# A change to a kernel

A Trainium2 kernel in raw Bass. Each change is traced through the code before it is run; then its result is given, and at the end why.

## The inputs

From the reference program:

~~~python
D_MODEL = 1024
BATCH = 1
SEQ = 128
DEPTH = 2
DEC_BATCH = 1
DEC_SEQ = 256
PAST_LEN = 128
GRID_W = 64
HEAD_DIM = 64
MIX_WIDTH = D_MODEL
NA_HEADS = MIX_WIDTH // (4 * HEAD_DIM)
GQA_Q_HEADS = MIX_WIDTH // (2 * HEAD_DIM)
GQA_KV_HEADS = GQA_Q_HEADS // 4
GQA_GROUP = GQA_Q_HEADS // GQA_KV_HEADS
FNET_CH = 64
FNET_GROUPS = MIX_WIDTH // (4 * FNET_CH)
NA_WIDTH = NA_HEADS * HEAD_DIM
GQA_WIDTH = GQA_Q_HEADS * HEAD_DIM
KV_WIDTH = GQA_KV_HEADS * HEAD_DIM
FNET_WIDTH = FNET_GROUPS * FNET_CH
IN_SPLITS = (NA_WIDTH, 2 * NA_WIDTH, 3 * NA_WIDTH, 3 * NA_WIDTH + GQA_WIDTH,
             3 * NA_WIDTH + GQA_WIDTH + KV_WIDTH, 3 * NA_WIDTH + GQA_WIDTH + 2 * KV_WIDTH)
IN_WIDTH = IN_SPLITS[-1] + FNET_WIDTH
NA_WIN_H = 8
NA_WIN_W = 16
Q_BLOCK = 128
ROPE_THETA = 10000.0
PEER_HEADS = 8
PEER_NKEYS = 128
PEER_EXPERTS = PEER_NKEYS * PEER_NKEYS
PEER_TOPK = 16
PEER_QDIM = 256
PEER_QHALF = PEER_QDIM // 2
PEER_TOK_BLOCK = 128
ALPHA = (2 * DEPTH) ** 0.25
def setup_inputs(seed: int = 0) -> dict:
    key = jax.random.key(seed)
    ks = jax.random.split(key, 28)
    f32 = jnp.float32
    nrm = lambda k, shape, s: jax.random.normal(k, shape, f32) * s
    L, D = DEPTH, D_MODEL
    return {
        "x_prompt": nrm(ks[0], (BATCH, SEQ, D), 1.0),
        "x_sample": nrm(ks[1], (DEC_BATCH, DEC_SEQ, D), 1.0),
        "c": nrm(ks[2], (DEC_BATCH, D), 1.0),
        "cache_na_k": nrm(ks[3], (DEC_BATCH, L, PAST_LEN, NA_HEADS, HEAD_DIM), 1.0),
        "cache_na_v": nrm(ks[4], (DEC_BATCH, L, PAST_LEN, NA_HEADS, HEAD_DIM), 1.0),
        "cache_gqa_k": nrm(ks[5], (DEC_BATCH, L, PAST_LEN, GQA_KV_HEADS, HEAD_DIM), 1.0),
        "cache_gqa_v": nrm(ks[6], (DEC_BATCH, L, PAST_LEN, GQA_KV_HEADS, HEAD_DIM), 1.0),
        "c_ctx": nrm(ks[7], (D,), 1.0),
        "w_in": nrm(ks[8], (L, D, IN_WIDTH), D ** -0.5),
        "q_gain": 1.0 + nrm(ks[9], (L, HEAD_DIM), 0.02),
        "k_gain": 1.0 + nrm(ks[10], (L, HEAD_DIM), 0.02),
        "na_rpb": nrm(ks[11], (L, NA_HEADS, 2 * NA_WIN_H - 1, 2 * NA_WIN_W - 1), 0.1),
        "w_fourier": nrm(ks[12], (L, FNET_GROUPS, FNET_CH, FNET_CH), FNET_CH ** -0.5),
        "w_out": nrm(ks[13], (L, MIX_WIDTH, D), BETA * MIX_WIDTH ** -0.5),
        "w_mod": nrm(ks[14], (L, D, 6 * D), D ** -0.5),
        "b_mod": nrm(ks[15], (L, 6 * D), 0.02),
        "ln1_g": 1.0 + nrm(ks[16], (L, D), 0.02),
        "ln1_b": nrm(ks[17], (L, D), 0.02),
        "ln2_g": 1.0 + nrm(ks[18], (L, D), 0.02),
        "ln2_b": nrm(ks[19], (L, D), 0.02),
        "peer_wq": nrm(ks[20], (L, D, PEER_HEADS * PEER_QDIM), D ** -0.5),
        "peer_subkeys": nrm(ks[21], (L, PEER_HEADS, 2, PEER_NKEYS, PEER_QHALF), PEER_QHALF ** -0.5),
        "peer_u": nrm(ks[22], (L, PEER_EXPERTS, D), D ** -0.5),
        "peer_v": nrm(ks[23], (L, PEER_EXPERTS, D), BETA),
    }
def setup_inputs(seed=0):
    import zlib
    import numpy as np
    out = dict(_drawn_inputs(seed))
    spreads = {}
    factors = {'q_gain': 8.0, 'na_rpb': 5.12}
    for name, (base, spread) in spreads.items():
        noise = np.random.default_rng([zlib.crc32(name.encode()), seed]).standard_normal(out[name].shape)
        drawn = base * np.exp(spread * noise) if base else spread * noise
        out[name] = __import__('jax').numpy.asarray(drawn.astype(out[name].dtype))
    for name, factor in factors.items():
        out[name] = (out[name] * factor).astype(out[name].dtype)
    return out
~~~

## The kernel

This version passes the check below. Parts that the changes do not touch are left out, as marked.

~~~python
from contextlib import ExitStack
import concourse.bass as bass
from concourse import mybir
F32 = mybir.dt.float32
BF16 = mybir.dt.bfloat16
U32 = mybir.dt.uint32
ALU = mybir.AluOpType
ACT = mybir.ActivationFunctionType
AX = mybir.AxisListType
P = 128
DEPTH = 2
D = 1024
NC = D // P
HD = 64
NA_H, Q_H, KV_H = 4, 8, 2
NA_Q, NA_K, NA_V, G_Q = 0, 256, 512, 768
G_K, G_V, FN = 1280, 1408, 1536
IN_W = 1792
RMS_HEADS = Q_H + KV_H
GRID_W = 64
EXPERTS = 16384
R_H, TOPK, KEYS = 8, 16, 128
PER_TOKEN = R_H * TOPK
ALPHA = (2 * DEPTH) ** 0.25
LN_EPS, RMS_EPS = 1e-5, 1e-6
SCALE = HD ** -0.5
LOWEST = -3.0e38
QUADRANT = 32
GROUPS_OF_PE = P // QUADRANT
TW = 256
WSLOTS = 3
G = 4
RING = 2 * G
GROUPS = PER_TOKEN // G
MIXES = [(0, 0), (0, 1), (1, 0), (1, 1)]
BLOCKS = [[0], [1, 2], [3], [4, 5]]
PART_SH1, PART_SC1, PART_G1, PART_SH2, PART_SC2, PART_G2 = range(6)
UNITS = 6
def modulation_steps(l, part):
    return [("mod", l, part, t) for t in range(D // TW + 1)]
def attention_steps(m):
    return [("att", m, n) for n in range(UNITS * len(BLOCKS[m]) + 2)]
def mix_start(m):
    qs = BLOCKS[m]
    return [("xT", q) for q in qs] + [("proj", m, n) for n in range(IN_W // TW)] + [("norm", q) for q in qs]
def mix_middle(m):
    l, latent = MIXES[m]
    qs = BLOCKS[m]
    steps = [("bias", l)] if latent else [("kvout", qs[0])]
    steps += [("qkT", q) for q in qs]
    att = attention_steps(m)
    for n in range(3):
        steps += att[2 * n:2 * n + 2] + [("four", m, n)]
    return steps + att[6:] + [("oT", q) for q in qs]
def mix_end(m):
    qs = BLOCKS[m]
    steps = [("gate", m)] + [("outp", m, n) for n in range(D // TW)]
    return steps + [("ln1", q, n) for q in qs for n in range(2)] + [("h2", q, n) for q in qs for n in range(2)]
def query_steps(m):
    q = BLOCKS[m][0]
    steps = []
    for n in range(R_H + 1):
        steps.append(("wq", m, n))
        if n and n % 2 == 0:
            steps += [("top", q, n // 2 - 1), ("pick", q, n // 2 - 1)]
    return steps + [("pick", q, 4), ("pick", q, 5)]
def route_steps(q):
    return [s for n in range(4) for s in (("top", q, n), ("pick", q, n))] + [("pick", q, 4), ("pick", q, 5)]
COST = {"mod": (4, 4), "bias": (2, 2), "xT": (3, 3), "proj": (4, 7), "norm": (4, 6), "qkT": (2, 2), "att": (2, 5),
        "four": (1, 2), "kvout": (0, 0), "oT": (1, 1), "gate": (3, 3), "outp": (4, 7), "ln1": (4, 4), "h2": (3, 3),
        "wq": (4, 8), "top": (4, 4), "pick": (5, 5), "ln2": (4, 4)}
TURNS = GROUPS + 2
def cost(step):
    by_mix = step[0] in ("proj", "att", "outp", "wq", "four")
    return COST[step[0]][by_mix and len(BLOCKS[step[1]]) - 1]
def beside(q, steps, ahead=0, behind=0):
    out, at, passed = [], 0, 0
    whole = sum(cost(s) for s in steps)
    for step in steps:
        until = ahead + (TURNS - ahead - behind) * passed // max(whole, 1)
        if until > at:
            out.append(("gather", q, at, until))
            at = until
        out.append(step)
        passed += cost(step)
    return out + [("gather", q, at, TURNS)]
def laid_between(steps, fill):
    out = []
    for n, step in enumerate(steps):
        out += [step] + fill[n:n + 1]
    return out + fill[len(steps):]
def build_schedule():
    def mod(part):
        return modulation_steps(0, part)
    fill = mod(PART_G1) + mod(PART_SH2) + mod(PART_SC2)
    middle = mix_middle(0)
    s = mod(PART_SH1) + mod(PART_SC1) + mix_start(0) + fill[:1]
    s += laid_between(middle, fill[1:len(middle) - 1])
    fill = fill[len(middle) - 1:]
    end = mix_end(0)
    ln1 = end.index(("ln1", 0, 0))
    s += end[:ln1 + 1] + fill + end[ln1 + 1:]
    tail = query_steps(0)
    g2 = mod(PART_G2)
    s += tail[:-2] + g2[:1] + tail[-2:-1] + g2[1:3] + tail[-1:] + g2[3:]
    s += beside(0, mix_start(1) + mix_middle(1) + mix_end(1) + query_steps(1), 0, 3)
    mods = [t for part in range(6) for t in modulation_steps(1, part)]
    s += beside(1, [("ln2", 0, 0), ("ln2", 0, 1)] + route_steps(2) + mods + mix_start(2), 2)
    s += beside(2, [("ln2", 1, 0), ("ln2", 1, 1)] + mix_middle(2) + mix_end(2) + query_steps(2), 2, 3)
    s += beside(3, [("ln2", 2, 0), ("ln2", 2, 1)] + mix_start(3) + mix_middle(3) + mix_end(3) + query_steps(3), 2, 3)
    s += beside(4, [("ln2", 3, 0), ("ln2", 3, 1)] + route_steps(5), 2, 3)
    s += beside(5, [("ln2", 4, 0), ("ln2", 4, 1)], 2) + [("ln2", 5, 0), ("ln2", 5, 1)]
    return s
SCHEDULE = build_schedule()
def units_of(m, n):
    units = [(q, u) for q in BLOCKS[m] for u in range(UNITS)]
    return [units[k] if 0 <= k < len(units) else None for k in (n - 2, n - 1, n)]
def rounds_of(step):
    kind, a = step[0], step[1:]
    if kind == "mod":
        l, part, t = a
        return ([("MR",) + a] if t < D // TW else []) + ([("MC", l, part, t - 1)] if t else [])
    if kind == "xT":
        return [("X", a[0])]
    if kind == "proj":
        return [("J",) + a]
    if kind == "qkT":
        return [("T0", a[0]), ("T1", a[0])]
    if kind == "att":
        return [(name,) + unit for name, unit in zip(("O", "PT", "A"), units_of(*a)) if unit]
    if kind == "four":
        m, part = a
        qs = BLOCKS[m]
        return ([("FY", q) for q in qs], [("FF", m)], [("FO", q) for q in qs])[part]
    if kind == "oT":
        return [("OT", a[0])]
    if kind == "gate":
        return [("G", BLOCKS[a[0]][0], 1)]
    if kind == "outp":
        return [("Z", q) for q in BLOCKS[a[0]]] if a[1] == 0 else []
    if kind == "h2":
        return [(("X2", "H2")[a[1]], a[0])]
    if kind == "wq":
        m, n = a
        return ([("WQ", m, n)] if n < R_H else []) + ([("SC", m, n - 1)] if n else [])
    if kind == "ln2" and a[1] == 0:
        return [("G", a[0], 2)]
    return []
ROUNDS = [r for s in SCHEDULE for r in rounds_of(s)]
PAIRS = 3
ROUND = {r: n for n, r in enumerate(ROUNDS)}
BY_DVE = {"MC", "O", "Z"}
BY_TILE = {"MR", "J", "Z", "SC"}
def numbered(kinds, keys):
    return {k: n + 1 for n, k in enumerate(k for s in SCHEDULE if s[0] in kinds for k in keys(s))}
def counted(rounds):
    return {r: n + 1 for n, r in enumerate(rounds)}
DRAINED_BY_DVE = counted(r for r in ROUNDS if r[0] in BY_DVE)
DRAINED_BY_ACT = counted(r for r in ROUNDS if r[0] not in BY_DVE)
FILLED = counted(r for r in ROUNDS if r[0] not in BY_TILE)
LN = numbered(("ln1", "ln2"), lambda s: [(s[1], 1 if s[0] == "ln1" else 2)] if s[2] else [])
NORM = numbered(("norm",), lambda s: [s[1]])
ROOTS = numbered(("norm", "ln1", "ln2"), lambda s: [] if s[0] != "norm" and s[2] else [(s[0], s[1])])
UNIT = numbered(("att",), lambda s: [unit for unit in units_of(s[1], s[2])[2:] if unit])
ROUTE = numbered(("pick",), lambda s: [s[1]] if s[2] == 5 else [])
GATE = numbered(("gate", "ln2"), lambda s: [(BLOCKS[s[1]][0], 1)] if s[0] == "gate" else [] if s[2] else [(s[1], 2)])
TILES = numbered(("mod", "proj", "outp", "wq"),
                 lambda s: [] if s[0] == "mod" and s[3] == D // TW or s[0] == "wq" and s[2] == R_H else [s])
def ln_before(step):
    return sum(s[0] in ("ln1", "ln2") and s[2] == 1 for s in SCHEDULE[:SCHEDULE.index(step)])
def routes_before(step):
    return sum(s[0] == "pick" and s[2] == 5 for s in SCHEDULE[:SCHEDULE.index(step)])
def mix_of(q):
    return next(m for m in range(4) if q in BLOCKS[m])
def place_in_mix(q):
    return q - BLOCKS[mix_of(q)][0]
def width(m):
    return P * len(BLOCKS[m])
def last_tile(key):
    kind = key[0]
    if kind == "Z":
        return ("outp", mix_of(key[1]), 3)
    return ({"MR": "mod", "J": "proj", "SC": "wq"}[kind],) + key[1:]
def tile_arrival(key):
    n = TILES[key]
    slot = (n - 1) % WSLOTS
    return slot, 16 * sum(2 if k[0] == "wq" else 1 for k, v in TILES.items() if (v - 1) % WSLOTS == slot and v <= n)
CONST = {}
_at = 0
# ... lines 190 to 193 left out
CONST_W = _at
NA_WIN_H, NA_WIN_W = 8, 16
ROWS_MAX_DIFF = 3
def hybrid_step(nc, i, o):
    ctx = ExitStack()
    with ctx:
        def sb(name, shape, dt=F32):
            return ctx.enter_context(nc.sbuf_tensor(name, shape, dt))
        def sem(name):
            return ctx.enter_context(nc.semaphore(name))
# ... lines 204 to 210 left out
        mod_cols = sb("mod_cols", [P, DEPTH, 6, NC, 2])
        b_mod = sb("b_mod_cols", [P, DEPTH, 6, NC])
        rows = sb("rows", [P, 2 * D])
        ln_rows = rows[:, :].rearrange("p (r n) -> p r n", r=2)
        bias = rows[:, :].rearrange("p (b h n) -> p b h n", b=2, h=NA_H)
# ... lines 216 to 266 left out
        def const(name):
            a, b = CONST[name]
            return consts[:, a:b]
# ... lines 270 to 276 left out
        iota = const("iota")
        acc = ctx.enter_context(nc.psum_tensor("acc", [P, 2, 512], F32))
        pairs = [ctx.enter_context(nc.psum_tensor(f"pair{n}", [P, 2, 512], F32)) for n in range(PAIRS)]
        consts_landed = sem("consts_landed")
        cond_landed = sem("cond_landed")
        x_landed = [sem(f"x_landed{n}") for n in range(3)]
        w_landed = [sem(f"w_landed{n}") for n in range(WSLOTS)]
        w_used = sem("w_used")
        gate_diag_ready = sem("gate_diag_ready")
        ln_rows_landed = sem("ln_rows_landed")
        ctx_landed = sem("ctx_landed")
        bias_landed = sem("bias_landed")
        kv_stored = sem("kv_stored")
        y_stored = sem("y_stored")
        filled = sem("filled")
        drained_by_act = sem("drained_by_act")
        drained_by_dve = sem("drained_by_dve")
        cond_exp = sem("cond_exp")
        cond_ready = sem("cond_ready")
        squares_ready = sem("squares_ready")
        root_in_ready = sem("root_in_ready")
        root_ready = sem("root_ready")
        norm_ready = sem("norm_ready")
        neg_max_ready = sem("neg_max_ready")
        ln_done = sem("ln_done")
        best_ready = sem("best_ready")
        gate_exp = sem("gate_exp")
        route_ready = sem("route_ready")
        acc_drained = sem("acc_drained")
        index_copied = sem("index_copied")
        issue_granted = sem("issue_granted")
        u_landed = [sem(f"u_landed{n}") for n in range(RING)]
        v_landed = [sem(f"v_landed{n}") for n in range(RING)]
        u_used = sem("u_used")
        v_used = sem("v_used")
        gelu_ready = sem("gelu_ready")
        weight_ready = sem("weight_ready")
# ... lines 314 to 316 left out
        N_CONST_DMAS = 4
        def pair(key):
            return pairs[ROUND[key] % PAIRS]
        def wait_filled(eng, key):
            if key[0] in BY_TILE:
                eng.wait_ge(w_used, TILES[last_tile(key)])
            else:
                eng.wait_ge(filled, FILLED[key])
            return pair(key)
        def wait_drained(eng, key):
            if key[0] in BY_DVE:
                eng.wait_ge(drained_by_dve, DRAINED_BY_DVE[key])
            else:
                eng.wait_ge(drained_by_act, DRAINED_BY_ACT[key])
        def turns_of(eng, q, h0, h1, turn, behind=0):
            base = q * GROUPS
            def one(h):
                n = base + h - behind
                turn(n // 2, n % 2)
# ... lines 336 to 348 left out
        def _(sp):
            sp.dma_start(cond[:, :, :], i["cond"]).then_inc(cond_landed, 16)
            def weights(key, src):
                n = TILES[key]
                slot = (n - 1) % WSLOTS
                if n > WSLOTS:
                    sp.wait_ge(w_used, n - WSLOTS)
                sp.dma_start(wtiles[:, slot, :, :], src).then_inc(w_landed[slot], 16)
                return slot
            def cols(w, l, n):
                return w[l, :, n * TW:(n + 1) * TW].rearrange("(c p) n -> p c n", p=P)
            for step in SCHEDULE:
# ... lines 361 to 385 left out
                elif kind in ("ln1", "ln2") and a[1] == 0:
# ... lines 387 to 390 left out
                    if which == 1 and MIXES[mix_of(a[0])][1]:
                        wait_filled(sp, ("O", BLOCKS[mix_of(a[0])][-1], 5))
                    for r, name in enumerate((f"ln{which}_g", f"ln{which}_b")):
                        sp.dma_start(ln_rows[:, r, :], i[name][l, :].partition_broadcast(P))\
# ... lines 395 to 409 left out
        def _(pool):
            def gather_u(turn, slot, half):
                pool.wait_ge(u_used, turn * RING + slot + 1)
                pool.sem_inc(issue_granted, 1)
                pool.indirect_dma_start(
                    out=u_rows[:, slot, :], out_offset=None, in_=i["peer_u"],
                    in_offset=bass.IndirectOffsetOnAxis(ap=u_index[:, half, slot:slot + 1], axis=0),
                ).then_inc(u_landed[slot], 16)
            def gather_v(turn, slot, half):
                pool.wait_ge(v_used, turn * RING + slot + 1)
                pool.sem_inc(issue_granted, 1)
                pool.indirect_dma_start(
                    out=v_rows[:, slot, :], out_offset=None, in_=i["peer_v"],
                    in_offset=bass.IndirectOffsetOnAxis(ap=v_index[:, half, slot:slot + 1], axis=0),
                ).then_inc(v_landed[slot], 16)
            RINGS = PER_TOKEN // RING
# ... lines 426 to 447 left out
        def _(pe):
            def open_round(key):
                if ROUND[key] >= PAIRS:
                    wait_drained(pe, ROUNDS[ROUND[key] - PAIRS])
                return pair(key)
            def tile(key):
                slot, n = tile_arrival(key)
                pe.wait_ge(w_landed[slot], n)
                return wtiles[:, slot, :, :]
            def transpose8(dst, src):
                for c in range(NC):
                    last = nc.tensor.transpose(dst[:, c // 4, (c % 4) * P:(c % 4 + 1) * P], src(c), ident)
                return last
            def scores_round(q, u):
                m, b = mix_of(q), place_in_mix(q)
                nk = 3 * P if MIXES[m][1] else P
                dst = open_round(("A", q, u))
                kp = min(u, 2)
                for h in range(2):
                    rows = slice(64 * h, 64 * h + 64)
                    last = nc.tensor.matmul(dst[:, h, 0:nk], qT[rows, u, b * P:(b + 1) * P], kT[rows, kp, 0:nk],
                                            start=True, stop=True, tile_position=(64 * h, 0))
                last.then_inc(filled, 1)
            def attention(m, n):
                latent = MIXES[m][1]
                chunks = 3 if latent else 1
                out_of, probs_of, scores_of = units_of(m, n)
                if n == 0:
                    wait_drained(pe, ("T1", BLOCKS[m][-1]))
                    if latent:
                        pe.wait_ge(ctx_landed, 32 * (MIXES[m][0] + 1))
                if out_of:
                    q, u = out_of
                    b = place_in_mix(q)
                    dst = open_round(("O", q, u))
                    wait_drained(pe, ("PT", q, u))
                    for h in range(2):
                        own = (NA_V + (2 * u + h) * HD) if u < 2 else (G_V + h * HD)
                        old = ((2 * u + h) * HD) if u < 2 else (256 + h * HD)
                        for k in range(chunks):
                            v = v_ctx[:, old:old + HD] if k == 2 else qkv[:, k, own:own + HD]
                            last = nc.tensor.matmul(dst[:, 0, h * HD:(h + 1) * HD], pT[:, h, k * P:(k + 1) * P], v,
                                                    start=(k == 0), stop=(k == chunks - 1))
                    last.then_inc(filled, 1)
                if probs_of:
                    q, u = probs_of
                    dst = open_round(("PT", q, u))
                    wait_drained(pe, ("A", q, u))
                    for h in range(2):
                        for k in range(chunks):
                            last = nc.tensor.transpose(dst[:, h, k * P:(k + 1) * P], probs[:, u % 2, h, k * P:(k + 1) * P], ident)
                    last.then_inc(filled, 1)
                if scores_of:
                    scores_round(*scores_of)
            def fourier(m, part):
                l, latent = MIXES[m]
                qs = BLOCKS[m]
                t = width(m)
                if part == 0:
                    wait_drained(pe, ("T1", qs[-1]))
                    for b, q in enumerate(qs):
                        dst = open_round(("FY", q))
                        for g in range(2):
# ... lines 511 to 534 left out
                def turn(pairs_before, half):
                    for j in range(G):
                        slot = half * G + j
                        pe.wait_ge(diag_ready, pairs_before * RING + slot + 1)
                        pe.wait_ge(v_landed[slot], pairs_before * 16 + 16)
                        for n in range(2):
                            last = nc.tensor.matmul(acc[:, n, :], diag[:, half, j, :], v_rows[:, slot, n * 512:(n + 1) * 512],
                                                    start=False, stop=True, skip_group_check=True)
                        last.then_inc(v_used, 1)
# ... lines 544 to 550 left out
            for step in SCHEDULE:
# ... lines 552 to 554 left out
                elif kind == "mod":
# ... lines 556 to 564 left out
                    if t:
                        dst = open_round(("MC", l, part, t - 1))
                        wait_drained(pe, ("MR", l, part, t - 1))
                        if step == ("mod", 0, 0, 1):
                            pe.wait_ge(consts_landed, 16 * N_CONST_DMAS)
                        for k in range(TW // P):
                            last = nc.tensor.matmul(dst[:, 0, 2 * k:2 * k + 2], mod_row[:, (t - 1) % 2, k * P:(k + 1) * P],
# ... lines 572 to 581 left out
                elif kind in ("proj", "outp"):
                    m, n = a
                    w = tile(step)
                    if n == 0:
                        for q in BLOCKS[m]:
                            wait_drained(pe, ("X" if kind == "proj" else "OT", q))
                    if kind == "proj":
                        both = open_round(("J", m, n))
# ... lines 590 to 599 left out
                elif kind == "qkT":
# ... lines 601 to 604 left out
                    pe.wait_ge(norm_ready, NORM[q])
                    wait_drained(pe, ("J", mix_of(q), IN_W // TW - 1))
                    parts = [src[:, NA_Q + k * P:NA_Q + (k + 1) * P] for k in range(2)]
                    parts += [src[:, G_Q + k * P:G_Q + (k + 1) * P] for k in range(4)]
# ... lines 609 to 658 left out
                        slot, _ = tile_arrival(("wq", m, n - 1))
# ... lines 660 to 665 left out
        def _(act):
            def drain(key, ops):
                for out, src in ops:
                    last = nc.scalar.copy(out, src)
                last.then_inc(drained_by_act, 1)
            def chunks(dst):
                return dst[:, :, :].rearrange("p a (c n) -> p (a c) n", n=P)
            def modulate(key, q, half):
                l, latent = q // 3, int(q % 3 > 0)
                b = place_in_mix(q)
                dst = wait_filled(act, key)
                for part in ((PART_SH1, PART_SC1), (PART_SH2, PART_SC2))[half]:
                    wait_drained(act, ("MC", l, part, D // TW - 1))
                for c in range(NC):
                    last = nc.scalar.activation(hT[:, c, b * P:(b + 1) * P], chunks(dst)[:, c, :], ACT.Identity,
                                                bias=mod_cols[:, l, 3 * half, c, latent:latent + 1],
                                                scale=mod_cols[:, l, 3 * half + 1, c, latent:latent + 1])
                last.then_inc(drained_by_act, 1)
            def square_root(key):
                n = RMS_HEADS if key[0] == "norm" else 1
                act.wait_ge(root_in_ready, ROOTS[key])
                nc.scalar.activation(root[:, 0:n], root_in[:, 0:n], ACT.Sqrt).then_inc(root_ready, 1)
            def exponentials(q, u):
                nk = 3 * P if MIXES[mix_of(q)][1] else P
                dst = wait_filled(act, ("A", q, u))
                act.wait_ge(neg_max_ready, UNIT[(q, u)])
                for h in range(2):
                    last = nc.scalar.activation(probs[:, u % 2, h, 0:nk], dst[:, h, 0:nk], ACT.Exp,
                                                bias=neg_max[:, u % 2, h:h + 1], scale=SCALE,
                                                accum_out=row_sum[:, u % 2, h:h + 1])
                last.then_inc(drained_by_act, 1)
            def attention(m, n):
                nk = 3 * P if MIXES[m][1] else P
                _, probs_of, scores_of = units_of(m, n)
                if probs_of:
                    key = ("PT",) + probs_of
                    dst = wait_filled(act, key)
                    drain(key, [(pT[:, :, 0:nk], dst[:, :, 0:nk])])
                if scores_of:
                    exponentials(*scores_of)
            def expert_weights(q, h0, h1):
                def diagonals(p, half):
                    act.wait_ge(weight_ready, p * 2 + half + 1)
                    for j in range(G):
                        act.wait_ge(v_used, p * RING + half * G + j + 1)
                        nc.scalar.activation(diag[:, half, j, :], ident, ACT.Copy, scale=weight[:, half, j:j + 1])\
                            .then_inc(diag_ready, 1)
                def gelus(p, half):
                    act.wait_ge(u_used, p * RING + (half + 1) * G + RING)
                    nc.scalar.activation(gelu[:, half, :], dots[:, half, :], ACT.Gelu).then_inc(gelu_ready, 1)
                def turn(p, half):
                    diagonals(p - 1 if half == 0 else p, 1 - half)
                    gelus(p, half)
# ... lines 719 to 722 left out
                if h0 <= GROUPS < h1:
                    diagonals((base + GROUPS - 1) // 2, 1)
            act.dma_start(consts[:, :], i["consts"]).then_inc(consts_landed, 16)
            act.dma_start(x_tok[:, 0, :], i["x_prompt"][0]).then_inc(x_landed[0], 16)
            act.dma_start(b_mod[:, :, :, :], i["b_mod"]).then_inc(consts_landed, 16)
            act.dma_start(gains[:, :, :, :], i["gains"].partition_broadcast(P)).then_inc(consts_landed, 16)
            act.dma_start(wf[:, :, :, :], i["wf"]).then_inc(consts_landed, 16)
            for b in range(2):
                act.dma_start(x_tok[:, b + 1, :], i["x_sample"][0, b * P:(b + 1) * P]).then_inc(x_landed[b + 1], 16)
            act.wait_ge(cond_landed, 16)
            nc.scalar.activation(cond_e[:, :, :], cond[:, :, :], ACT.Exp, scale=-1.0).then_inc(cond_exp, 1)
            for step in SCHEDULE:
                kind, a = step[0], step[1:]
                if kind == "gather":
                    expert_weights(*a)
                elif kind == "mod":
                    if a[2] < D // TW:
                        key = ("MR",) + a
                        dst = wait_filled(act, key)
                        drain(key, [(mod_row[:, a[2] % 2, :], dst[:, 0, 0:TW])])
                    if step == ("mod", 0, 0, 0):
                        act.wait_ge(consts_landed, 16 * N_CONST_DMAS)
                elif kind == "xT":
                    modulate(("X", a[0]), a[0], 0)
                elif kind == "proj":
                    m, n = a
                    nb = len(BLOCKS[m])
                    if n == 0 and m:
                        act.wait_ge(route_ready, routes_before(step))
                        if ln_before(step):
                            act.wait_ge(ln_done, ln_before(step))
                        if m == 2:
                            act.wait_ge(kv_stored, 64)
                    dst = wait_filled(act, ("J", m, n))
                    drain(("J", m, n), [(qkv[:, 0:nb, n * TW:(n + 1) * TW], dst[:, 0:nb, 0:TW])])
                elif kind == "norm":
                    q = a[0]
                    wait_drained(act, ("J", mix_of(q), IN_W // TW - 1))
                    if NORM[q] > 1:
                        act.wait_ge(norm_ready, NORM[q] - 1)
                    nc.scalar.activation(squares, qkv[:, place_in_mix(q), G_Q:G_V], ACT.Square).then_inc(squares_ready, 1)
                    square_root(("norm", q))
                elif kind == "qkT":
                    q = a[0]
                    at = slice(place_in_mix(q) * P, (place_in_mix(q) + 1) * P)
                    dst = chunks(wait_filled(act, ("T0", q)))
                    drain(("T0", q), [(qT[:, :, at], dst[:, 0:6, :]), (kT[:, 0:2, at], dst[:, 6:8, :])])
                    dst = chunks(wait_filled(act, ("T1", q)))
                    drain(("T1", q), [(kT[:, 2, at], dst[:, 0, :]), (hT[:, 0:2, at], dst[:, 1:3, :])])
                elif kind == "att":
                    attention(*a)
                elif kind == "four":
                    m, part = a
                    if part == 0:
                        for b, q in enumerate(BLOCKS[m]):
                            dst = wait_filled(act, ("FY", q))
                            drain(("FY", q), [(fy[:, b, :], dst[:, 0, :])])
# ... lines 780 to 782 left out
                    else:
                        for b, q in enumerate(BLOCKS[m]):
                            dst = wait_filled(act, ("FO", q))
                            drain(("FO", q), [(qkv[:, b, FN:IN_W], dst[:, 0, 0:IN_W - FN])])
                elif kind == "oT":
                    q = a[0]
                    at = slice(place_in_mix(q) * P, (place_in_mix(q) + 1) * P)
                    dst = wait_filled(act, ("OT", q))
                    drain(("OT", q), [(hT[:, :, at], chunks(dst))])
                elif kind == "gate" or kind == "ln2" and a[1] == 0:
                    key = ("G", BLOCKS[a[0]][0], 1) if kind == "gate" else ("G", a[0], 2)
                    if ln_before(step):
                        act.wait_ge(ln_done, ln_before(step))
# ... lines 796 to 798 left out
                    drain(key, [(gate_b, dst[:, :, :])])
                    if kind == "ln2":
                        square_root(("ln2", a[0]))
                elif kind == "ln1" and a[1] == 0:
                    square_root(("ln1", a[0]))
                elif kind == "h2":
                    q, part = a
                    if part == 0:
                        modulate(("X2", q), q, 1)
                    else:
                        if q >= 3:
                            act.wait_ge(ln_done, LN[(q - 3, 2)])
                        dst = wait_filled(act, ("H2", q))
                        drain(("H2", q), [(h_tok[:, q % 3, :].rearrange("p (a n) -> p a n", a=2), dst[:, :, :])])
                elif kind == "wq":
                    m, n = a
                    nb, t = len(BLOCKS[m]), width(m)
                    if n < R_H:
                        dst = wait_filled(act, ("WQ", m, n))
                        drain(("WQ", m, n), [(qpT[:, n % 2, :, 0:t], dst[:, :, 0:t])])
                    if n == 1:
                        act.wait_ge(ln_done, ln_before(step))
                        if not MIXES[m][1]:
                            act.wait_ge(kv_stored, 64 * (MIXES[m][0] + 1))
                    if n:
                        dst = wait_filled(act, ("SC", m, n - 1))
                        drain(("SC", m, n - 1), [(scores[:, 0:nb, (n - 1) * TW:n * TW], dst[:, 0:nb, 0:TW])])
                elif kind == "pick" and a[1] == 3:
                    act.wait_ge(best_ready, ROUTE[a[0]])
                    nc.scalar.activation(gate_e[:, :, :], gate_e[:, :, :], ACT.Exp).then_inc(gate_exp, 1)
        @block.vector
        def _(dve):
            links = [0]
            def link(ins):
                links[0] += 1
                ins.then_inc(dve_chain, 1)
                dve.wait_ge(dve_chain, links[0])
            def spread(ap, shape):
                return ap.to_broadcast(shape)
            def maxima(q, u):
                m, b = mix_of(q), place_in_mix(q)
                nk = 3 * P if MIXES[m][1] else P
                dst = wait_filled(dve, ("A", q, u))
                if MIXES[m][1] and u < 2:
                    link(nc.vector.tensor_tensor(dst[:, :, 0:2 * P], dst[:, :, 0:2 * P], bias[:, b, 2 * u:2 * u + 2, :], ALU.add))
                link(nc.vector.reduce_max(maxes[:, :], dst[:, :, 0:nk], AX.X))
                nc.vector.tensor_scalar(neg_max[:, u % 2, :], maxes[:, :], -SCALE, None, ALU.mult).then_inc(neg_max_ready, 1)
                dve.wait_ge(neg_max_ready, UNIT[(q, u)])
            def attention(m, n):
                out_of, _, scores_of = units_of(m, n)
                if out_of:
                    q, u = out_of
                    b = place_in_mix(q)
                    wait_drained(dve, ("A", q, u))
                    link(nc.vector.reciprocal(inv_sum[:, :], row_sum[:, u % 2, :]))
                    dst = wait_filled(dve, ("O", q, u))
                    if u < 2:
                        out = qkv[:, b, 2 * u * HD:(2 * u + 2) * HD].rearrange("p (i d) -> p i d", i=2)
                    else:
                        out = qkv[:, b, G_Q:G_Q + Q_H * HD].rearrange("p (g i d) -> p i g d", g=2, i=4)[:, u - 2]
                    nc.vector.tensor_tensor(out, dst[:, 0, 0:2 * HD].rearrange("p (i d) -> p i d", i=2),
                                            spread(inv_sum[:, :].unsqueeze(2), [P, 2, HD]), ALU.mult)\
                        .then_inc(drained_by_dve, 1)
                    wait_drained(dve, ("O", q, u))
                if scores_of:
                    maxima(*scores_of)
            def layer_norm(q, which, part):
# ... lines 866 to 868 left out
                if part == 0:
                    zz = z.rearrange("p (a n) -> p a n", a=2)
                    wait_drained(dve, ("G", BLOCKS[mix_of(q)][0] if which == 1 else q, which))
                    if which == 1:
                        dst = wait_filled(dve, ("Z", q))
                        if l == 0:
                            dve.wait_ge(x_landed[q], 16)
                        nc.vector.tensor_tensor(zz, dst[:, :, :], gate_b, ALU.mult).then_inc(drained_by_dve, 1)
                        wait_drained(dve, ("Z", q))
                    else:
# ... lines 879 to 884 left out
                    link(nc.vector.bn_aggr(mean_var[:, :], stats[:, :, :]))
                    nc.vector.tensor_scalar(root_in[:, 0:1], mean_var[:, 1:2], LN_EPS, None, ALU.add).then_inc(root_in_ready, 1)
                    return
                dve.wait_ge(root_ready, ROOTS[("ln1" if which == 1 else "ln2", q)])
                link(nc.vector.reciprocal(rroot[:, 0:1], root[:, 0:1]))
                link(nc.vector.tensor_scalar(z, z, mean_var[:, 0:1], rroot[:, 0:1], ALU.subtract, ALU.mult))
                dve.wait_ge(ln_rows_landed, 32 * LN[key])
                link(nc.vector.tensor_tensor(z, z, ln_rows[:, 0, :], ALU.mult))
                nc.vector.tensor_tensor(x, z, ln_rows[:, 1, :], ALU.add).then_inc(ln_done, 1)
                dve.wait_ge(ln_done, LN[key])
            def rms_norm_and_rotate(q):
                l, latent, b = q // 3, q % 3 > 0, place_in_mix(q)
                dve.wait_ge(squares_ready, NORM[q])
                link(nc.vector.reduce_sum(root_in[:, :], squares.rearrange("p (h d) -> p h d", d=HD), AX.X))
                nc.vector.tensor_scalar(root_in[:, :], root_in[:, :], 1.0 / HD, RMS_EPS, ALU.mult, ALU.add).then_inc(root_in_ready, 1)
                dve.wait_ge(root_ready, ROOTS[("norm", q)])
                link(nc.vector.reciprocal(rroot[:, :], root[:, :]))
                x = qkv[:, b, G_Q:G_V].rearrange("p (h d) -> p h d", d=HD)
                t1, t2, t3 = (t.rearrange("p (h d) -> p h d", d=HD) for t in (turned, turned2, squares))
                out = [x[:, 0:Q_H].rearrange("p (i g) d -> p g i d", g=KV_H), x[:, Q_H:]]
                def grouped(t):
                    return [t[:, 0:Q_H].rearrange("p (g i) d -> p g i d", g=KV_H), t[:, Q_H:]]
# ... lines 907 to 941 left out
            def pick_experts(q, part):
# ... lines 943 to 977 left out
                nc.vector.tensor_tensor(gates[:, slot, :].rearrange("p (h k) -> p h k", h=R_H), gate_e[:, :, :],
                                        spread(gate_n[:, :].unsqueeze(2), [P, R_H, TOPK]), ALU.mult).then_inc(route_ready, 1)
                dve.wait_ge(route_ready, ROUTE[q])
            def gate_on_diagonals(key):
                q, which = key
                part = PART_G1 if which == 1 else PART_G2
                wait_drained(dve, ("MC", q // 3, part, D // TW - 1))
                wait_filled(dve, ROUNDS[ROUND[("G", q, which)] - 1])
                column = mod_cols[:, q // 3, part, :, int(q % 3 > 0)]
                nc.vector.tensor_tensor(z.rearrange("p (c n) -> p c n", c=NC), spread(ident.unsqueeze(1), [P, NC, P]),
                                        spread(column.unsqueeze(2), [P, NC, P]), ALU.mult).then_inc(gate_diag_ready, 1)
            def expert_dots(q, h0, h1):
                slot_q = q % 3
                if h0 == 0:
                    wait_drained(dve, ("H2", q))
                    if q == 0:
                        dve.sem_inc(u_used, RING)
                def weigh(p, half, at):
                    dve.wait_ge(gelu_ready, p * 2 + half + 1)
                    nc.vector.tensor_tensor(weight[:, half, :], gelu[:, half, :], gates[:, slot_q, bass.ds(at, G)], ALU.mult)\
                        .then_inc(weight_ready, 1)
                def dot(p, half):
                    for j in range(G):
                        slot = half * G + j
                        dve.wait_ge(u_used, p * RING + slot + RING)
                        dve.wait_ge(u_landed[slot], p * 16 + 16)
                        nc.vector.tensor_tensor_reduce(out=products[:, :], in0=u_rows[:, slot, :], in1=h_tok[:, slot_q, :],
                                                       scale=1.0, scalar=0.0, op0=ALU.mult, op1=ALU.add,
                                                       accum_out=dots[:, half, j:j + 1]).then_inc(u_used, 1)
                first = q * GROUPS // 2
                def turn(p, half):
                    weigh(p - 1 if half == 0 else p, 1 - half, (p - first) * RING + half * G - G)
                    dot(p, half)
                if h0 == 0:
                    dot(first, 0)
                turns_of(dve, q, max(h0, 1), min(h1, GROUPS), turn)
                if h0 <= GROUPS < h1:
                    weigh(first + GROUPS // 2 - 1, 1, PER_TOKEN - G)
            dve.wait_ge(cond_landed, 16)
            dve.wait_ge(cond_exp, 1)
            link(nc.vector.tensor_scalar(cond_e[:, :, :], cond_e[:, :, :], 1.0, None, ALU.add))
            link(nc.vector.reciprocal(cond_e[:, :, :], cond_e[:, :, :]))
            link(nc.vector.memset(cond_s[:, :, :], 0.0))
            nc.vector.tensor_tensor(cond_s[:, :, 0:2], cond[:, :, :], cond_e[:, :, :], ALU.mult).then_inc(cond_ready, 1)
            for step in SCHEDULE:
                kind, a = step[0], step[1:]
                if kind == "gather":
                    expert_dots(*a)
                elif kind == "mod":
                    l, part, t = a
                    if step == ("mod", 0, 0, 0):
                        dve.wait_ge(consts_landed, 16 * N_CONST_DMAS)
                    if t:
                        key = ("MC", l, part, t - 1)
                        dst = wait_filled(dve, key)
                        chunk = slice((t - 1) * TW // P, t * TW // P)
                        nc.vector.scalar_tensor_tensor(
                            out=mod_cols[:, l, part, chunk, :], in0=dst[:, 0, 0:2 * TW // P].rearrange("p (c k) -> p c k", k=2),
                            scalar=float(part in (PART_SC1, PART_SC2)),
                            in1=spread(b_mod[:, l, part, chunk].unsqueeze(2), [P, TW // P, 2]),
                            op0=ALU.add, op1=ALU.add).then_inc(drained_by_dve, 1)
                elif kind == "bias":
                    dve.wait_ge(bias_landed, 64 * (a[0] + 1))
                    by_row = rows[:, :].rearrange("p (n c) -> p n c", c=GRID_W)
                    link(nc.vector.scalar_tensor_tensor(out=by_row, in0=by_row, scalar=1.0 / SCALE,
                                                        in1=spread(window.unsqueeze(1), [P, 2 * D // GRID_W, GRID_W]),
                                                        op0=ALU.mult, op1=ALU.add))
                elif kind == "norm":
                    rms_norm_and_rotate(a[0])
                elif kind == "att":
                    attention(*a)
                elif kind == "ln1":
                    layer_norm(a[0], 1, a[1])
                elif kind == "gate":
                    gate_on_diagonals((BLOCKS[a[0]][0], 1))
                elif kind == "ln2":
                    if a[1] == 0:
                        gate_on_diagonals((a[0], 2))
                    layer_norm(a[0], 2, a[1])
                elif kind == "top":
                    q, n = a
                    m, b = mix_of(q), place_in_mix(q)
                    wait_drained(dve, ("SC", m, 2 * n + 1))
                    top_sixteen([(scores[:, b, n * KEYS:(n + 1) * KEYS], top_s[:, n], top_i[:, n])
                                 for n in range(4 * n, 4 * n + 4)])
                elif kind == "pick":
                    pick_experts(*a)
def constants():
    import numpy as np
    def place(name, rows, value):
        a, b = CONST[name]
        out[rows, a:b] = np.asarray(value, np.float64).reshape(out[rows, a:b].shape).astype(np.float32)
    out = np.zeros((P, CONST_W), np.float32)
    place("ident", slice(None), np.eye(P))
    place("ones", slice(None), np.ones((P, P)))
    pos = np.arange(2 * P)
    inv = (1.0 / (np.float32(10000.0) ** (np.arange(16, dtype=np.float32) / np.float32(16)))).astype(np.float32)
    table = np.zeros((2 * P, 2, HD))
    for half, where in enumerate((pos // GRID_W, pos % GRID_W)):
        angle = (where.astype(np.float32)[:, None] * inv).astype(np.float64)
        at = 32 * half
# ... lines 1079 to 1082 left out
    def dft(n):
        angle = 2 * np.pi * (np.outer(np.arange(n), np.arange(n)) % n) / n
        return np.stack([np.cos(angle), -np.sin(angle)]) / np.sqrt(n)
# ... lines 1086 to 1095 left out
    place("window", slice(None), np.tile(np.where(inside, 0.0, -1e30), (2, 1)))
    place("halves", slice(None), np.tile(np.eye(QUADRANT)[:, :2], (GROUPS_OF_PE, 1)))
    place("iota", slice(None), np.tile(np.arange(TOPK), (P, 1)))
    return out
def bias_by_columns(rpb):
    import numpy as np
    out = np.zeros((DEPTH, GRID_W, NA_H, 2 * ROWS_MAX_DIFF + 1, GRID_W), rpb.dtype)
    first = NA_WIN_H - 1 - ROWS_MAX_DIFF
    for column in range(GRID_W):
        lo, hi = max(column - NA_WIN_W + 1, 0), min(column + NA_WIN_W, GRID_W)
        out[:, column, :, :, lo:hi] = rpb[:, :, first:first + 2 * ROWS_MAX_DIFF + 1,
                                          lo - column + NA_WIN_W - 1:hi - column + NA_WIN_W - 1]
    return out
def kernel(**inputs):
# ... lines 1110 to 1118 left out
    def keys_by_channel(k):
        return k.transpose(0, 2, 3, 1).reshape(n, -1, P, P)
# ... lines 1121 to 1138 left out
    i = {k[3:]: nc.dram_tensor(k, v.shape, mybir.dt.from_np(v.dtype), kind="ExternalInput").ap() for k, v in arrays.items()}
    o = {k: nc.dram_tensor(f"out_{k}", s, F32, kind="ExternalOutput").ap() for k, s in outs.items()}
# ... lines 1141 to 1146 left out
~~~

## The check

Each version is built for the chip and then run in the instruction-level simulator with its race detector on. The run must end, and the outputs must be finite and agree with the reference within bounds. A version can fail by a data race, a semaphore race, a deadlock, NaN or inf, wrong values, a read of memory that it has not written, or a refusal by the build. The simulator fills memory that was never written with NaN and refuses most reads of bytes that still belong to an earlier tile. The race detector takes semaphore waits and drains, with what follows from them, as order. Queue order serves between TensorE's matmuls and transposes, except in the row-tile case below; on another engine it does not order a compute instruction's write after an earlier compute instruction's read, whatever the distance. It also counts as data races, when nothing orders them, two engines on one PSUM bank and 32-partition quadrant, reads included; two matmuls from different row tiles of one tiling mode into one bank and quadrant; and two Pool instructions in which different Q7 cores both read or both write the same 16 partitions, the cores being counted from each operand's start partition. A wait on an engine's compute instruction covers its earlier compute instructions. Most reads of SBUF or PSUM bytes last written under another tensor's name are refused, padding included.

## Change 1, to the kernel above

~~~diff
--- before.py
+++ after.py
@@ -66,13 +66,13 @@
     return steps + [("pick", q, 4), ("pick", q, 5)]
 def route_steps(q):
     return [s for n in range(4) for s in (("top", q, n), ("pick", q, n))] + [("pick", q, 4), ("pick", q, 5)]
-COST = {"mod": (4, 4), "bias": (2, 2), "xT": (3, 3), "proj": (4, 7), "norm": (4, 6), "qkT": (2, 2), "att": (2, 5),
-        "four": (1, 2), "kvout": (0, 0), "oT": (1, 1), "gate": (3, 3), "outp": (4, 7), "ln1": (4, 4), "h2": (3, 3),
+COST = {"mod": (3, 3), "bias": (2, 2), "xT": (3, 3), "proj": (4, 7), "norm": (4, 6), "qkT": (2, 2), "att": (3, 9),
+        "four": (0, 0), "kvout": (0, 0), "oT": (1, 1), "gate": (3, 3), "outp": (4, 7), "ln1": (4, 4), "h2": (3, 3),
         "wq": (4, 8), "top": (4, 4), "pick": (5, 5), "ln2": (4, 4)}
 TURNS = GROUPS + 2
 def cost(step):
     by_mix = step[0] in ("proj", "att", "outp", "wq", "four")
-    return COST[step[0]][by_mix and len(BLOCKS[step[1]]) - 1]
+    return COST[step[0]][by_mix and len(BLOCKS[step[1]]) - 1] + 3 * (step[0] == "pick" and step[2] >= 4)
 def beside(q, steps, ahead=0, behind=0):
     out, at, passed = [], 0, 0
     whole = sum(cost(s) for s in steps)
@@ -84,28 +84,23 @@
         out.append(step)
         passed += cost(step)
     return out + [("gather", q, at, TURNS)]
-def laid_between(steps, fill):
+def filled_in(steps, fill, counts):
     out = []
-    for n, step in enumerate(steps):
-        out += [step] + fill[n:n + 1]
-    return out + fill[len(steps):]
+    for step in steps:
+        out.append(step)
+        for _ in range(counts.get(step[0], 0)):
+            if fill:
+                out.append(fill.pop(0))
+    return out
+FILL = {"norm": 3, "qkT": 1, "att": 1, "four": 1, "ln1": 2, "h2": 1, "top": 1, "pick": 1}
 def build_schedule():
-    def mod(part):
-        return modulation_steps(0, part)
-    fill = mod(PART_G1) + mod(PART_SH2) + mod(PART_SC2)
-    middle = mix_middle(0)
-    s = mod(PART_SH1) + mod(PART_SC1) + mix_start(0) + fill[:1]
-    s += laid_between(middle, fill[1:len(middle) - 1])
-    fill = fill[len(middle) - 1:]
-    end = mix_end(0)
-    ln1 = end.index(("ln1", 0, 0))
-    s += end[:ln1 + 1] + fill + end[ln1 + 1:]
-    tail = query_steps(0)
-    g2 = mod(PART_G2)
-    s += tail[:-2] + g2[:1] + tail[-2:-1] + g2[1:3] + tail[-1:] + g2[3:]
+    s = modulation_steps(0, PART_SH1) + modulation_steps(0, PART_SC1)
+    fill = [t for part in range(PART_G1, 6) for t in modulation_steps(0, part)]
+    fill += [t for part in range(6) for t in modulation_steps(1, part)]
+    s += filled_in(mix_start(0) + mix_middle(0), fill, FILL)
+    s += filled_in(mix_end(0) + query_steps(0), fill, FILL)
     s += beside(0, mix_start(1) + mix_middle(1) + mix_end(1) + query_steps(1), 0, 3)
-    mods = [t for part in range(6) for t in modulation_steps(1, part)]
-    s += beside(1, [("ln2", 0, 0), ("ln2", 0, 1)] + route_steps(2) + mods + mix_start(2), 2)
+    s += beside(1, [("ln2", 0, 0), ("ln2", 0, 1)] + route_steps(2) + fill + mix_start(2), 2)
     s += beside(2, [("ln2", 1, 0), ("ln2", 1, 1)] + mix_middle(2) + mix_end(2) + query_steps(2), 2, 3)
     s += beside(3, [("ln2", 2, 0), ("ln2", 2, 1)] + mix_start(3) + mix_middle(3) + mix_end(3) + query_steps(3), 2, 3)
     s += beside(4, [("ln2", 3, 0), ("ln2", 3, 1)] + route_steps(5), 2, 3)
@@ -149,7 +144,7 @@
 ROUNDS = [r for s in SCHEDULE for r in rounds_of(s)]
 PAIRS = 3
 ROUND = {r: n for n, r in enumerate(ROUNDS)}
-BY_DVE = {"MC", "O", "Z"}
+BY_DVE = {"O", "Z"}
 BY_TILE = {"MR", "J", "Z", "SC"}
 def numbered(kinds, keys):
     return {k: n + 1 for n, k in enumerate(k for s in SCHEDULE if s[0] in kinds for k in keys(s))}
@@ -292,6 +287,7 @@
         drained_by_act = sem("drained_by_act")
         drained_by_dve = sem("drained_by_dve")
         cond_exp = sem("cond_exp")
+        b_mod_ready = sem("b_mod_ready")
         cond_ready = sem("cond_ready")
         squares_ready = sem("squares_ready")
         root_in_ready = sem("root_in_ready")
@@ -466,7 +462,7 @@
                 for h in range(2):
                     rows = slice(64 * h, 64 * h + 64)
                     last = nc.tensor.matmul(dst[:, h, 0:nk], qT[rows, u, b * P:(b + 1) * P], kT[rows, kp, 0:nk],
-                                            start=True, stop=True, tile_position=(64 * h, 0))
+                                            start=True, stop=True)
                 last.then_inc(filled, 1)
             def attention(m, n):
                 latent = MIXES[m][1]
@@ -740,6 +736,17 @@
                         key = ("MR",) + a
                         dst = wait_filled(act, key)
                         drain(key, [(mod_row[:, a[2] % 2, :], dst[:, 0, 0:TW])])
+                    if a[2]:
+                        l, part, t = a
+                        key = ("MC", l, part, t - 1)
+                        dst = wait_filled(act, key)
+                        if key == ("MC", 0, 0, 0):
+                            act.wait_ge(b_mod_ready, 1)
+                        for k in range(TW // P):
+                            c = (t - 1) * TW // P + k
+                            last = nc.scalar.activation(mod_cols[:, l, part, c, :], dst[:, 0, 2 * k:2 * k + 2], ACT.Identity,
+                                                        bias=b_mod[:, l, part, c:c + 1])
+                        last.then_inc(drained_by_act, 1)
                     if step == ("mod", 0, 0, 0):
                         act.wait_ge(consts_landed, 16 * N_CONST_DMAS)
                 elif kind == "xT":
@@ -823,7 +830,7 @@
                     if n:
                         dst = wait_filled(act, ("SC", m, n - 1))
                         drain(("SC", m, n - 1), [(scores[:, 0:nb, (n - 1) * TW:n * TW], dst[:, 0:nb, 0:TW])])
-                elif kind == "pick" and a[1] == 3:
+                elif kind == "pick" and a[1] == 4:
                     act.wait_ge(best_ready, ROUTE[a[0]])
                     nc.scalar.activation(gate_e[:, :, :], gate_e[:, :, :], ACT.Exp).then_inc(gate_exp, 1)
         @block.vector
@@ -1019,23 +1026,13 @@
             link(nc.vector.reciprocal(cond_e[:, :, :], cond_e[:, :, :]))
             link(nc.vector.memset(cond_s[:, :, :], 0.0))
             nc.vector.tensor_tensor(cond_s[:, :, 0:2], cond[:, :, :], cond_e[:, :, :], ALU.mult).then_inc(cond_ready, 1)
+            dve.wait_ge(consts_landed, 16 * N_CONST_DMAS)
+            scales = b_mod[:, :, :, :].rearrange("p l (h s) c -> p l h s c", s=3)[:, :, :, PART_SC1]
+            nc.vector.tensor_scalar(scales, scales, 1.0, None, ALU.add).then_inc(b_mod_ready, 1)
             for step in SCHEDULE:
                 kind, a = step[0], step[1:]
                 if kind == "gather":
                     expert_dots(*a)
-                elif kind == "mod":
-                    l, part, t = a
-                    if step == ("mod", 0, 0, 0):
-                        dve.wait_ge(consts_landed, 16 * N_CONST_DMAS)
-                    if t:
-                        key = ("MC", l, part, t - 1)
-                        dst = wait_filled(dve, key)
-                        chunk = slice((t - 1) * TW // P, t * TW // P)
-                        nc.vector.scalar_tensor_tensor(
-                            out=mod_cols[:, l, part, chunk, :], in0=dst[:, 0, 0:2 * TW // P].rearrange("p (c k) -> p c k", k=2),
-                            scalar=float(part in (PART_SC1, PART_SC2)),
-                            in1=spread(b_mod[:, l, part, chunk].unsqueeze(2), [P, TW // P, 2]),
-                            op0=ALU.add, op1=ALU.add).then_inc(drained_by_dve, 1)
                 elif kind == "bias":
                     dve.wait_ge(bias_landed, 64 * (a[0] + 1))
                     by_row = rows[:, :].rearrange("p (n c) -> p n c", c=GRID_W)
~~~

### Trace

1. Hunks, in order.
 - `COST` and `cost`: new weights for mod, att, four and late picks. These only move `gather` cut points.
 - `filled_in` and `FILL` replace `laid_between`. `build_schedule` now puts `mod` steps after norm, qkT, att, four, ln1, h2, top and pick. The order of `SCHEDULE`, `ROUNDS` and `TILES` changes.
 - `BY_DVE` loses "MC", so MC drains count on `drained_by_act`.
 - New semaphore `b_mod_ready`.
 - `scores_round` loses `tile_position`.
 - ACT drains MC from a pair into `mod_cols` with bias `b_mod`.
 - ACT's `gate_e` exponential moves from pick 3 to pick 4.
 - DVE adds 1 to the scale parts of `b_mod` once, and loses its `mod` branch.

2. `cost`: `3 * (step[0] == "pick" and step[2] >= 4)` short-circuits for two-item steps such as ("bias", l). `whole` stays positive, and `until` stays below TURNS = 34. Gathers remain contiguous ranges with the same `ahead` and `behind`. The left-out `turns_of` and `experts_sum` are not judged. Closed.

3. Fill placement by hand. `fill` holds 4 layer-0 parts and 6 layer-1 parts of 5 steps each: 50 steps. In mix 0's start and middle: norm 3, qkT 1, att 8, four 3, which is 15. Those are exactly G1, SH2 and SC2, complete before ("gate", 0). In `mix_end(0)`: ln1 takes 4 (G2 t=0..3) and h2 takes 2 (G2 t=4, then ("mod",1,0,0)). So G2 is ready for ("ln2",0,0) and SH2/SC2 for h2. Every MC is scheduled before its reader.

4. MC on ACT: is `b_mod` ready? DVE waits `consts_landed` 64, writes `scales`, and increments `b_mod_ready`; ACT waits for 1 at the first MC. `(h s)` with s=3 at index 1 selects parts 1 and 4, which are SC1 and SC2, so the sum equals the former one. The bias operand is [P, 1] fp32 and the input is PSUM, which ScalarE may read. Within a mod step ACT drains MR t and then MC t-1, the order of `rounds_of`, so the `drained_by_act` numbering agrees. `gate_on_diagonals` waits on the new counter through `wait_drained`. Closed.

5. `scores_round`: operands start at partitions 0 and 64, and outputs in separate 2 KiB banks `dst[:, h]`. The Trainium skill says a tile position must match the operands' start partitions. Whether the builder derives that position by default is not shown. This stays a small open risk.

6. ACT's `gate_e` exponential at pick 4 waits `best_ready` for the same q. The partner lines in `pick_experts` are left out, so nothing is concluded from them.

7. Do the inserted mods keep `w_used` in `TILES` order? `wait_filled` for kinds in `BY_TILE` does `eng.wait_ge(w_used, TILES[last_tile(key)])`, with `BY_TILE = {"MR", "J", "Z", "SC"}`. For ("SC", m, n) `last_tile` is ("wq", m, n). But `rounds_of` puts SC n-1 in step ("wq", m, n), so the tile of wq n is counted as used only in step wq n+1. WQ itself is not in `BY_TILE` and signals `filled`. The numbering therefore needs that no other tile step stand between wq n and wq n+1.

8. Which steps stand there now? `query_steps(0)` gives wq 0, wq 1, wq 2, top 0, pick 0, wq 3. `FILL` gives one mod after top and one after pick. By step 3 these are ("mod",1,0,1) and ("mod",1,0,2), both with t < 4 and so both with a weight tile. Write T for `TILES[("wq",0,2)]`. Then mod t=1 is T+1, mod t=2 is T+2, and wq 3 is T+3. In the passing version the mods of `g2` came only after `tail[:-2]`, behind the last wq.

9. Rounds from there, as offsets: WQ2, SC1, MR1 (r), MC0 (r+1), MR2 (r+2), MC1 (r+3), WQ3 (r+4), SC2 (r+5). After step wq 2, `w_used` is T-1, since SC1 counted wq 1 and SC2 is still to come.
 - PE, MR1: `w_used` becomes T. ACT at MR1 waits for T+1 and stops.
 - PE, MC0: its pair needs WQ2 drained, which ACT did in step wq 2. ("MR",1,0,0) was drained before any wq. MC0 is filled.
 - PE, MR2: its pair needs SC1 drained; ACT needed only T-1. SP's load of T+2 needs `w_used` at T-1. MR2 runs and `w_used` becomes T+1.
 - ACT wakes, drains MR1 and MC0, then at MR2 waits for T+2.
 - PE, MC1: its pair needs MR1 drained, done. MC1 is filled.
 - PE, WQ3: its pair needs MC0 drained, done. SP's load of T+3 needs T, met. WQ3 is filled.
 - PE, SC2: `open_round` waits for round r+2, MR2, to be drained.

10. Can anything else raise `w_used` to T+2? The next increment in PE order is SC2's own. PE holds SC2 for `drained_by_act` of MR2. ACT holds MR2 for `w_used` at T+2. SP only waits on `w_used`, and DVE neither increments it nor drains MR2. Could PE increment it at WQ3 instead? The left-out PE lines cannot do so consistently with the wait for SC on `TILES[("wq", m, n)]`: ACT would then read SC's pair before it was filled in the passing version. The cycle is closed.

11. Does a different fault come earlier? ACT's MR1 wait was late rather than early, so no unfilled bank is read. SP may load wq 3 into wq 2's slot after MR1's increment (T), since T+3 and T share a slot modulo 3. If the sub-keys sit in that slot they would be overwritten before SC2. The increment follows WQ2 on PE, though, so WQ2's reads are ordered before that load, and SC2, the remaining reader, never issues. No race precedes the stop.

12. The b_mod path, the MC counts and the fill coverage close. The default tile position is only a possible build objection. The cycle between PE at SC2 and ACT at MR2 holds on every timing, from in-order queues and the printed waits. The forecast is a deadlock in the first query phase, after wq 2 of block 0.

Verdict before the run: it deadlocks (chance of passing: 4 in 100).

### Result

The version deadlocked.

~~~text
DeadlockException: Deadlock detected!
simulate(): machine quiescent with 30 timeline(s) still parked — deadlock:
  core 0 I-11986: parked on SemWait { wait: SyncWait { sync_type: semaphore, id: 116, ant_name: Some("drained_by_act"), wait_mode: sem_ge_imm, wait_value: Some(91), wait_reg: None }, receive_overhead_ns: 7 }
  core 0 I-149: parked on SemWait { wait: SyncWait { sync_type: semaphore, id: 108, ant_name: Some("w_used"), wait_mode: sem_ge_imm, wait_value: Some(41), wait_reg: None }, receive_overhead_ns: 0 }
  core 0 I-3728: parked on SemWait { wait: SyncWait { sync_type: semaphore, id: 116, ant_name: Some("drained_by_act"), wait_mode: sem_ge_imm, wait_value: Some(86), wait_reg: None }, receive_overhead_ns: 12 }
[cut]
~~~

## Trying a fix

Steps 7 to 10 found this. With T = 39, `w_used` 41 is ACT's wait at ("MR", 1, 0, 2); `drained_by_act` 86 is that round, awaited by PE for ("SC", 0, 2); 91 is ("SC", 0, 3), awaited by DVE at ("top", 0, 1).

~~~diff
--- before.py
+++ after.py
@@ -99,5 +99,8 @@
     fill += [t for part in range(6) for t in modulation_steps(1, part)]
     s += filled_in(mix_start(0) + mix_middle(0), fill, FILL)
-    s += filled_in(mix_end(0) + query_steps(0), fill, FILL)
+    tail = query_steps(0)
+    after_scores = tail.index(("wq", 0, R_H)) + 1
+    s += filled_in(mix_end(0), fill, FILL) + tail[:after_scores]
+    s += filled_in(tail[after_scores:], fill, FILL)
     s += beside(0, mix_start(1) + mix_middle(1) + mix_end(1) + query_steps(1), 0, 3)
     s += beside(1, [("ln2", 0, 0), ("ln2", 0, 1)] + route_steps(2) + fill + mix_start(2), 2)
~~~

No weight tile now stands between wq n and wq n+1, so each SC count matches its tile again. Four mods, ("mod", 1, 0, 1) to ("mod", 1, 0, 4), follow the last SC round; the other 25 go into `beside(1, ...)`. G2 still finishes in `mix_end(0)`. The remaining risks are the default tile position in `scores_round` and the moved exponential, whose partner waits in `pick_experts` are left out; both look likely to hold. Chance of passing: 83 in 100.

The patched version passed the check.

The pass confirms the cure: no counted tile now stands between one wq and the next, with no wait added or dropped. It was not run on a chip. Six fill places after `top` and `pick` 0 to 2 are given up; dropping both keys from `FILL` would also do, but loses four more. "`w_used` 41 is ACT's wait" is not certain of the printed entry: SP waits for 41 too, before tile 44, `("mod", 1, 0, 3)`. If the instruction numbers follow the order in which the code writes the engines' blocks, as 3728 for PE and 11986 for DVE suggest, I-149 is SP's wait. ACT's wait for 41 then belongs to the entries that were cut; the cycle is the same.

## Why change 1 failed

The rule comes from the code: `wait_filled` reads `w_used` as a count in `TILES` order, while `rounds_of` places a wq tile's SC round one step late. Before the change, the mods of `g2` stood behind the last wq. A chip would hang too (not run): the cycle consists of the program's own semaphore waits on in-order streams, and the Trainium skill on hangs lists unsatisfiable waits first.

The trace in hindsight. The forecast of a deadlock was right, and by the real cause. Steps 7 to 10 decided it and hold. The fill count of 15 in step 3 recounts.

Step 5 left the default tile position open; the patched version keeps that line, so the check accepts it. Step 6 rested on left-out `pick_experts` and concluded nothing; the pick 4 exponential also stands in the patched version. Step 11 leaned on unseen reads of the slot, which the outcome did not need.

To carry over. When work is interleaved into a chain that shares one counting semaphore, check at which later step each item is actually counted; an item counted one step late admits no other counted item in between, unless the numbers waited for follow the order of counting.
